# A change to a kernel

A Trainium2 kernel in raw Bass. Each change is traced through the code before it is run; then its result is given, and at the end why.

## The inputs

From the reference program:

~~~python
D_MODEL = 1024
BATCH = 1
SEQ = 512
DEPTH = 1
DEC_BATCH = 1
DEC_SEQ = 1024
PAST_LEN = 128
GRID_W = 64
HEAD_DIM = 64
N_Q_HEADS = 8
N_KV_HEADS = 2
Q_PER_KV = N_Q_HEADS // N_KV_HEADS
ATTN_WIDTH = N_Q_HEADS * HEAD_DIM
KV_WIDTH = N_KV_HEADS * HEAD_DIM
POOL_WINDOWS = (2, 4, 8, 16)
N_POOL_GROUPS = len(POOL_WINDOWS)
POOL_WIDTH = D_MODEL - ATTN_WIDTH
POOL_GROUP_DIM = POOL_WIDTH // N_POOL_GROUPS
MIX_WIDTH = ATTN_WIDTH + POOL_WIDTH
IN_WIDTH = ATTN_WIDTH + 2 * KV_WIDTH + POOL_WIDTH
D_FF = 4 * D_MODEL
Q_BLOCK = 128
ROPE_THETA = 10000.0
EPS = 1e-6
kernel_name = "hymba_attn_pool_encoder"
_drawn_inputs = setup_inputs
def setup_inputs(seed: int = 0) -> dict:
    key = jax.random.key(seed)
    ks = jax.random.split(key, 13)
    f32 = jnp.float32
    def nrm(k, shape, scale):
        return jax.random.normal(k, shape, f32) * scale
    return {
        "x_prompt": nrm(ks[0], (BATCH, SEQ, D_MODEL), 1.0),
        "x_sample": nrm(ks[1], (DEC_BATCH, DEC_SEQ, D_MODEL), 1.0),
        "norm1_g": 1.0 + nrm(ks[2], (DEPTH, D_MODEL), 0.05),
        "w_in": nrm(ks[3], (DEPTH, D_MODEL, IN_WIDTH), D_MODEL ** -0.5),
        "q_norm_g": 1.0 + nrm(ks[4], (DEPTH, HEAD_DIM), 0.05),
        "k_norm_g": 1.0 + nrm(ks[5], (DEPTH, HEAD_DIM), 0.05),
        "w_pool": nrm(ks[6], (DEPTH, N_POOL_GROUPS, POOL_GROUP_DIM, POOL_GROUP_DIM), POOL_GROUP_DIM ** -0.5),
        "pool_scale": 1.0 + nrm(ks[7], (DEPTH, POOL_WIDTH), 0.1),
        "w_out": nrm(ks[8], (DEPTH, MIX_WIDTH, D_MODEL), MIX_WIDTH ** -0.5),
        "norm2_g": 1.0 + nrm(ks[9], (DEPTH, D_MODEL), 0.05),
        "w_up": nrm(ks[10], (DEPTH, D_MODEL, D_FF), D_MODEL ** -0.5),
        "w_down": nrm(ks[11], (DEPTH, D_FF, D_MODEL), D_FF ** -0.5),
    }
def setup_inputs(seed=0):
    import zlib
    import numpy as np
    out = dict(_drawn_inputs(seed))
    spreads = {}
    factors = {'q_norm_g': 8.0, 'k_norm_g': 8.0}
    for name, (base, spread) in spreads.items():
        noise = np.random.default_rng([zlib.crc32(name.encode()), seed]).standard_normal(out[name].shape)
        drawn = base * np.exp(spread * noise) if base else spread * noise
        out[name] = __import__('jax').numpy.asarray(drawn.astype(out[name].dtype))
    for name, factor in factors.items():
        out[name] = (out[name] * factor).astype(out[name].dtype)
    return out
~~~

## The kernel

This version passes the check below. Parts that the changes do not touch are left out, as marked.

~~~python
from contextlib import ExitStack
import numpy as np
import concourse.bass as bass
from concourse import mybir
ALU = mybir.AluOpType
ACT = mybir.ActivationFunctionType
AX = mybir.AxisListType
F32 = mybir.dt.float32
F32R = mybir.dt.float32r
P = 128
D = 1024
KT = D // P
HEAD = 64
NQ, NKV = 8, 2
NQK = NQ + NKV
ATT = NQ * HEAD
QKW = NQK * HEAD
QKVW = ATT + 2 * NKV * HEAD
# ... lines 19 to 22 left out
T = SEQ_P + SEQ_S
TT = T // P
NB = T // 512
FF = 4 * D
FC = 256
FT = FC // P
# ... lines 29 to 35 left out
SEQS = ((0, SEQ_P), (SEQ_P, SEQ_S))
UP0 = (0, SEQ_P + 2 * PAD)
UPW = T + 4 * PAD
def hybrid_layer(nc, x, g1, w_in, gqk, w_pool, pool_scale, w_out, g2, w_up, w_down,
                 ident_d, rope_d, edge_d, y):
    with ExitStack() as ctx:
# ... lines 42 to 51 left out
        ssqk = at("ssqk", 864, [NQK])
        rsqk = at("rsqk", 928, [NQK])
# ... lines 54 to 58 left out
        msqk = at("msqk", 1184, [NQK])
        epsx = at("epsx", 1248, [1])
        epsqk = at("epsqk", 1280, [NQK])
# ... lines 62 to 73 left out
        R = X + 24576 + 4 * GROUPS * UPW
# ... lines 75 to 77 left out
        S = R + 43008
# ... lines 79 to 115 left out
        wdhi = at("wdhi", R2 + 49152, [FT, D], F32R)
        wdlo = at("wdlo", R2 + 57344, [FT, D], F32R)
        hid_hi = at("hid_hi", C, [3, FT, 512], F32R)
        hid_lo = at("hid_lo", C + 12288, [3, FT, 512], F32R)
# ... lines 120 to 122 left out
        wdraw = at("wdraw", C + 49152, [FT, D])
# ... lines 124 to 150 left out
        u_done = sem("u_done")
        u_saved = sem("u_saved")
        qk_copied = sem("qk_copied")
        qk_squared = sem("qk_squared")
        v_hi = sem("v_hi")
        v_lo = sem("v_lo")
        qk_summed = sem("qk_summed")
        msqk_done = sem("msqk_done")
        rsqk_done = sem("rsqk_done")
        qn_done = sem("qn_done")
        qg_done = sem("qg_done")
        cos_done = sem("cos_done")
        sin_done = sem("sin_done")
        rope_done = sem("rope_done")
        qkT_done = sem("qkT_done")
        qkT_saved = sem("qkT_saved")
# ... lines 167 to 203 left out
        x2_done = sem("x2_done")
# ... lines 205 to 208 left out
        xs2_done = sem("xs2_done")
        xT2_done = sem("xT2_done")
        h2_hi = sem("h2_hi")
        h2_lo = sem("h2_lo")
        y_in = [sem(f"y_in{b}") for b in range(NB)]
        wu_in = sem("wu_in")
        wd_in = sem("wd_in")
        wu_hi = sem("wu_hi")
        wu_lo = sem("wu_lo")
        wd_hi = sem("wd_hi")
        wd_lo = sem("wd_lo")
        up_done = sem("up_done")
        relu_done = sem("relu_done")
        sq_done = sem("sq_done")
        hid_hi_done = sem("hid_hi_done")
        hid_lo_done = sem("hid_lo_done")
# ... lines 225 to 230 stand in the diff
            def __init__(self, n):
                self.n = n
                self.start, self.len = SEQS[n]
                self.per = 1 if n == 0 else 4
                self.tiles = 1024 // self.len
                self.halves = 2 if n == 0 else 1
                self.kts = self.len // P
            def job(self, pair, idx):
                return NQ // 2 * self.n + pair * self.per + idx
            def turn(self, pair, idx, k):
# ... lines 241 to 292 left out
        def unit_columns(m):
            g, b = m // NB, m % NB
# ... lines 295 to 299 left out
        def _(sp):
# ... lines 301 to 310 left out
                if k == 4:
                    load_x(2, 0)
            for k in (0, KT // 2):
                sp.dma_start(wraw[:, k:k + KT // 2, QKVW:],
                             w_in[k * P:(k + KT // 2) * P, QKVW:].rearrange("(k p) n -> p k n", p=P)
                             ).then_inc(w_u_in[k // (KT // 2)], 16)
            load_x(3, 1)
            sp.dma_start(gqkb[:], gqk.partition_broadcast(P)).then_inc(gqk_in, 16)
            sp.dma_start(rope[:, 0], rope_d[0]).then_inc(rope_in[0], 16)
            sp.dma_start(rope[:, 1], rope_d[1]).then_inc(rope_in[1], 16)
# ... lines 321 to 328 stand in the diff
                for i in range(2):
                    load_x(h * 2 + i, i)
                    load_rope(h * 2 + i - 2, i)
            load_rope(TT - 2, 0)
            load_rope(TT - 1, 1)
            def double_k(seg, kv):
                a, b = kv * 64, (1 - kv) * 64
                for ready, kx in ((k_hi, KA[seg]), (k_lo, KB[seg])):
                    sp.wait_ge(ready, seg * NKV + kv + 1)
                    sp.dma_start(kx[b:b + 64, kv].bitcast(F32), kx[a:a + 64, kv].bitcast(F32)
# ... lines 339 to 346 stand in the diff
            def move_out(s, pair, idx, half):
                n = s.out(pair, idx, half)
                a, b = half * 64, (1 - half) * 64
                sp.wait_ge(o_copied, n + 1)
                sp.dma_start(o_part[a:a + 64], o_full[b:b + 64, half]).then_inc(o_moved[half], 16)
            for pair in range(NQ // 2):
                if pair < NKV:
                    double_k(1, pair)
                for half in range(2):
                    move_out(seqs[0], pair, 0, half)
# ... lines 357 to 360 left out
                if idx == 2:
                    sp.wait_ge(s_done, seqs[1].group(NQ // 2, 0, 0))
                    sp.dma_start(woraw[:, 4:], wo[:, 4:]).then_inc(wo_in[1], 16)
                move_out(seqs[1], NQ // 2 - 1, idx, idx % 2)
            sp.dma_start(g2b[:], g2.partition_broadcast(P)).then_inc(g2_in, 16)
            sp.wait_ge(wo_hi, KT)
            sp.wait_ge(wo_lo, KT)
            for i in range(2):
                sp.dma_start(x2in[:, i], x[i * P:(i + 1) * P]).then_inc(x2_in[i], 16)
            sp.dma_start(wuraw[:], w_up[0]).then_inc(wu_in, 16)
# ... lines 371 to 391 stand in the diff
            reload(1)
            reload(2)
            with sp.Fori(1, NCH) as c:
                sp.wait_ge(wu_hi, c)
                sp.wait_ge(wu_lo, c)
                sp.dma_start(wuraw[:], w_up[bass.ds(c, 1)].rearrange("a p k f -> (a p) k f")).then_inc(wu_in, 16)
                sp.wait_ge(wd_hi, c)
                sp.wait_ge(wd_lo, c)
                sp.dma_start(wdraw[:], w_down[bass.ds(c * FC, FC)].rearrange("(f p) n -> p f n", p=P)
                             ).then_inc(wd_in, 16)
            for b in range(NB - 1):
                sp.wait_ge(acc_done, (NCH - 1) * TT + 4 * (b + 1))
                sp.dma_start(y[b * 512:(b + 1) * 512].rearrange("(t p) n -> p t n", p=P),
                             yacc[:, 4 * b:4 * b + 4]).then_inc(y_out, 16)
            for t in range(TT - 4, TT):
                sp.wait_ge(acc_done, (NCH - 1) * TT + t + 1)
                sp.dma_start(y[t * P:(t + 1) * P], yacc[:, t]).then_inc(y_out, 16)
# ... lines 409 to 414 stand in the diff
                return pe.matmul(out, w_lo, m_hi, start=False, stop=stop)
            def transpose_x(t):
                pe.wait_ge(xs_done, t + 1)
                pe.wait_ge(hT_lo, t)
                for k in range(KT):
                    mm = pe.transpose(psw[:, k * P:(k + 1) * P], xs[:, k * P:(k + 1) * P], ident[:])
                mm.then_inc(xT_done, 1)
# ... lines 422 to 431 stand in the diff
                        mm = three(out, hThi[buf][:, k, tok:tok + P], hTlo[buf][:, k, tok:tok + P],
# ... lines 433 to 439 stand in the diff
                    c0 = QKVW + g * P
                    for k in range(KT):
                        mm = three(ps[:, 4 + g // 2, (g % 2) * 256:(g % 2) * 256 + 256],
                                   wihi[:, k, c0:c0 + P], wilo[:, k, c0:c0 + P],
# ... lines 444 to 451 stand in the diff
                mm.then_inc(qkT_done, 1)
            def project_block(n, last):
                for i in range(4):
                    t = n * 4 + i
                    project_qkv(t, i)
                    if not (last and i >= 2):
                        transpose_x(t + 2)
                    if i % 2:
                        def between(g):
                            if g == 2:
# ... lines 462 to 485 left out
            def transpose_p(s, pair, idx, k):
# ... lines 487 to 491 left out
                for qt in range(4):
                    u, c0 = (qt, 0) if s.n else (2 * half + qt // 2, (qt % 2) * 512)
                    c0 += (k % s.kts) * P
                    mm = pe.transpose(ps[:, 4 + k % 3, qt * P:(qt + 1) * P],
                                      prob[s.parity(pair, idx)][:, u, c0:c0 + P], ident[:])
# ... lines 497 to 525 left out
                        parts = [scores, values] if (k + 1) % s.kts else [values, scores]
                        for part in parts:
                            if part is values:
                                values(s, pair, idx, k)
                            elif scored_in(s, pair, idx, k):
                                scores(*scored_in(s, pair, idx, k))
                        if last and idx == 3:
                            if k == 0:
                                map_pool(0)
                            map_pool(k + 1)
            def first_scores(u):
# ... lines 537 to 544 stand in the diff
            transpose_x(1)
            with pe.Fori(0, NB - 1) as n:
# ... lines 547 to 554 stand in the diff
            scores(seqs[0], 1, 0, 2)
            for pair in range(NQ // 2):
                attend(seqs[0], pair)
            with pe.Fori(0, NQ // 2 - 1) as pair:
                attend(seqs[1], pair)
            attend(seqs[1], NQ // 2 - 1, True)
            for m in range(9, GROUPS * NB):
                map_pool(m)
# ... lines 563 to 569 stand in the diff
                    for c in (chi, clo):
                        for h in range(2):
                            pe.matmul(ps[:, 2 * i + h], c[:, i, k], wohi[:, k, h * 512:(h + 1) * 512],
                                      start=(k == 0 and c is chi), stop=False)
                for k in range(KT):
                    if isinstance(t, int) and t == 0:
                        pe.wait_ge(wo_lo, k + 1)
                    for h in range(2):
                        mm = pe.matmul(ps[:, 2 * i + h], chi[:, i, k], wolo[:, k, h * 512:(h + 1) * 512],
# ... lines 579 to 586 stand in the diff
            project_out(0, 0)
            with pe.Fori(0, TT // 2 - 1) as h2:
                t = h2 * 2 + 1
                for i in range(2):
                    project_out(t + i, (1 + i) % 2)
                    transpose_x2(t + i - 1)
# ... lines 593 to 599 stand in the diff
                    n = (c * NB + b) * FT + f
                    if not isinstance(n, int) or n >= 2:
                        pe.wait_ge(relu_done, n - 1)
                    for k in range(KT):
                        mm = three(ps[:, 6 + f], wuhi[:, k, f * P:(f + 1) * P], wulo[:, k, f * P:(f + 1) * P],
                                   h2hi[:, k, b * 512:(b + 1) * 512], h2lo[:, k, b * 512:(b + 1) * 512],
                                   k == 0, k == KT - 1)
                    mm.then_inc(up_done, 1)
# ... lines 608 to 614 stand in the diff
                    n = c * TT + t
                    if not isinstance(n, int) or n >= 3:
                        pe.wait_ge(acc_done, n - 2)
                    tok = (t % 4) * P
                    for h in range(2):
                        for f in range(FT):
                            mm = three(ps[:, 2 * (t % 3) + h],
                                       hid_hi[:, b, f, tok:tok + P], hid_lo[:, b, f, tok:tok + P],
                                       wdhi[:, f, h * 512:(h + 1) * 512], wdlo[:, f, h * 512:(h + 1) * 512],
                                       f == 0, f == FT - 1)
                    mm.then_inc(down_done, 1)
            def mlp_chunk(c, between=None):
                up_block(c, 0, between)
                up_block(c, 1)
                down_block(c, 0)
                up_block(c, 2)
                down_block(c, 1)
                down_block(c, 2)
            mlp_chunk(0, lambda: transpose_x2(TT - 1))
            with pe.Fori(1, NCH) as c:
# ... lines 635 to 640 stand in the diff
                act.wait_ge(x_in[i], 16 * (t // 2) + 16)
                act.wait_ge(msx_done, t)
                act.wait_ge(ssx_done, t)
                act.activation(junk[:], xin[:, i], ACT.Square, scale=D ** -0.5, accum_out=ssx[:]).then_inc(ssx_done, 1)
            def split_hT(t, i):
                act.wait_ge(xT_done, t + 1)
                copy(hThi[i // 2][:, :, (i % 2) * P:(i % 2) * P + P],
                     psw[:, 0:D].rearrange("p (k c) -> p k c", k=KT)).then_inc(hT_hi, 1)
            def split_wi(k):
                act.wait_ge(w_in_in[k], 16)
                copy(wihi[:, k, 0:QKVW], wraw[:, k, 0:QKVW]).then_inc(wi_hi, 1)
            def split_wi_u(k):
# ... lines 653 to 659 stand in the diff
            split_wi(0)
            square_x(1, 1)
            split_hT(0, 0)
            for k in range(1, 3):
                split_wi(k)
            split_hT(1, 1)
            for k in range(3, 6):
                split_wi(k)
            square_x(2, 0)
            for k in range(6, KT):
                split_wi(k)
            for k in range(KT):
# ... lines 672 to 678 stand in the diff
            def split_q(s, pair, idx, unit):
                j = s.job(pair, idx)
                half = s.half_of(idx, unit * s.kts)
                a, c0 = half * 64, s.start + idx // 2 * 512
                if not isinstance(j, int) or j >= 2:
                    act.wait_ge(s_done, GRP * (j - 1))
                if isinstance(j, int) and j == 0 and unit == 0:
                    act.wait_ge(xT_done, TT)
                copy(Qs[a:a + 64, 2 * s.parity(pair, idx) + unit], QT[a:a + 64, bass.ds(pair, 1), c0:c0 + 512]
                     .rearrange("p a c -> p (a c)")).then_inc(q_hi, 1)
            def exps(s, pair, idx, u):
                act.wait_ge(max_done, s.group(pair, idx, u) + 1)
                b = s.parity(pair, idx)
                for h in range(s.tiles):
                    c0, q = h * s.len, u * s.tiles + h
                    ins = act.activation(prob[b][:, u, c0:c0 + s.len],
                                         psw[:, (u % 2) * 1024 + c0:(u % 2) * 1024 + c0 + s.len],
                                         ACT.Exp, bias=nmax[:, b, q:q + 1], accum_out=rsum[:, b, q:q + 1])
                ins.then_inc(exp_done, 1)
            def project_block(n, last):
# ... lines 699 to 713 stand in the diff
                    if last and i == 1:
                        split_k(0, 0)
                        split_k(0, 1)
                        for unit in range(2):
                            split_q(seqs[0], 0, 0, unit)
# ... lines 719 to 725 stand in the diff
                        split_q(seqs[0], 1, 0, 1)
# ... lines 727 to 733 stand in the diff
            with act.Fori(0, NB - 1) as n:
                project_block(n, False)
            project_block(NB - 1, True)
            def split_p(s, pair, idx, k):
                act.wait_ge(pT_done, s.turn(pair, idx, k) + 1)
                copy(pThi[:, k % 4], ps[:, 4 + k % 3]).then_inc(pT_hi, 1)
            def copy_out(s, pair, idx, half):
                n = s.out(pair, idx, half * (s.n == 0))
                last = s.kts * (half + 1) if s.n == 0 else STEPS
                act.wait_ge(pv_done, s.turn(pair, idx, last))
# ... lines 744 to 750 left out
            def split_d(m):
                g, b, c0 = unit_columns(m)
# ... lines 753 to 756 left out
                copy(dhi[:, m % 4], up[:, g, c0:c0 + 512]).then_inc(d_hi, 1)
# ... lines 758 to 765 left out
            def attend(s, pair, last=False):
                for idx in range(s.per):
                    for k in range(STEPS):
# ... lines 769 to 778 left out
                            split_p(*transposed_in(s, pair, idx, k))
                        if k % s.kts == s.kts - 1:
                            copy_out(s, pair, idx, s.half_of(idx, k))
                        if exped_in(s, pair, idx, k):
                            exps(*exped_in(s, pair, idx, k))
                        if q_split_in(s, pair, idx, k):
                            split_q(*q_split_in(s, pair, idx, k))
                        if last and idx == 2 and k % 2 == 0:
                            split_d(k // 2)
                        if last and idx == 1 and k == 6:
# ... lines 789 to 795 stand in the diff
            split_p(seqs[0], 0, 0, 1)
            exps(seqs[0], 1, 0, 1)
            for pair in range(NQ // 2):
                attend(seqs[0], pair)
            with act.Fori(0, NQ // 2 - 1) as pair:
                attend(seqs[1], pair)
            attend(seqs[1], NQ // 2 - 1, True)
            split_d(11)
            save_z(9)
            def split_c(t, i):
                if not isinstance(t, int) or t >= 2:
# ... lines 807 to 813 stand in the diff
            def split_h2(t):
                act.wait_ge(xT2_done, t + 1)
                copy(h2hi[:, :, bass.ds(t * P, P)], psw[:, 2048:3072].rearrange("p (k c) -> p k c", k=KT)
                     ).then_inc(h2_hi, 1)
            def split_wu(c):
                act.wait_ge(wu_in, 16 * c + 16)
                act.wait_ge(up_done, FT * NB * c)
                copy(wuhi[:], wuraw[:]).then_inc(wu_hi, 1)
            act.wait_ge(z_act, GROUPS)
            split_c(0, 0)
# ... lines 824 to 826 left out
            act.wait_ge(z_dve, GROUPS * NB - GROUPS)
# ... lines 828 to 830 left out
            with act.Fori(0, TT // 2 - 1) as h2:
                t = h2 * 2 + 1
                for i in range(2):
                    split_c(t + i + 1, i % 2)
                    square_x2(t + i, (1 + i) % 2)
                    split_h2(t + i - 1)
            square_x2(TT - 1, 1)
            split_h2(TT - 2)
            split_h2(TT - 1)
            def hidden(c, b):
# ... lines 841 to 855 stand in the diff
                if not last:
                    split_wu(c + 1)
            act.wait_ge(ss2_done, TT)
            with act.Fori(0, NCH - 1) as c:
                mlp_chunk(c, False)
# ... lines 861 to 866 stand in the diff
                dve.wait_ge(rsx_done, t + 1)
                dve.wait_ge(xT_done, t)
                dve.scalar_tensor_tensor(xs[:], xin[:, i], rsx[:, 0:1], g1b[:], ALU.mult, ALU.mult
                                         ).then_inc(xs_done, 1)
            def split_hT(t, i):
                dve.wait_ge(hT_hi, t + 1)
                c0 = (i % 2) * P
                minus(hTlo[i // 2][:, :, c0:c0 + P], psw[:, 0:D].rearrange("p (k c) -> p k c", k=KT),
                      hThi[i // 2][:, :, c0:c0 + P]).then_inc(hT_lo, 1)
            def split_wi(k):
# ... lines 877 to 895 left out
            def split_k(seg, kv):
                c0, n = SEQS[seg]
                a = kv * 64
                dve.wait_ge(k_hi, seg * NKV + kv + 1)
                minus(KB[seg][a:a + 64, kv], QT[a:a + 64, 4, c0:c0 + n], KA[seg][a:a + 64, kv]
# ... lines 901 to 910 left out
                                  AX.X, ALU.max, negate=True).then_inc(max_done, 1)
            def inverses(s, pair, idx, u):
                b, q0, q1 = s.parity(pair, idx), u * s.tiles, (u + 1) * s.tiles
                dve.wait_ge(exp_done, s.group(pair, idx, u) + 1)
                dve.reciprocal(rinv[:, b, q0:q1], rsum[:, b, q0:q1]).then_inc(inv_done, 1)
            def project_block(n, last):
                for i in range(4):
                    t = n * 4 + i
                    dve.wait_ge(v_hi, t + 1)
                    minus(V[:, bass.ds(t, 1), :, HEAD:].rearrange("p a v d -> p (a v) d"),
# ... lines 921 to 927 stand in the diff
                    if not (last and i >= 1):
                        scale_x(t + 3, (i + 3) % 2)
                    if last and i == 1:
                        split_k(0, 0)
                        split_k(0, 1)
                        split_q(0, 0)
                        split_q(0, 1)
# ... lines 935 to 955 stand in the diff
            project_block(NB - 1, True)
            def group_values(pair, part):
                k0, k1 = part * 4, part * 4 + 4
                t0 = SEQS[1][0] // P
                dve.tensor_copy(Vg[:, k0:k1], V[:, t0 + k0:t0 + k1, bass.ds(pair_kv(pair), 1), :]
                                .rearrange("p t a d -> p t (a d)").bitcast(F32)).then_inc(vg_done, 1)
            def split_p(s, pair, idx, k):
                dve.wait_ge(pT_hi, s.turn(pair, idx, k) + 1)
                minus(pTlo[:, k % 4], ps[:, 4 + k % 3], pThi[:, k % 4]).then_inc(pT_lo, 1)
            def save_z(m):
# ... lines 966 to 1027 left out
            def residual(t, i):
                dve.wait_ge(out_done, t + 1)
                dve.wait_ge(x2_in[i], 16 * (t // 2) + 16)
                dve.tensor_tensor(x2in[:, i], x2in[:, i], psw[:, i * 1024:(i + 1) * 1024], ALU.add
                                  ).then_inc(x2_done, 1)
            def scale_x2(t, i):
                dve.wait_ge(rs2_done, t + 1)
                dve.wait_ge(xT2_done, t)
                dve.scalar_tensor_tensor(xs2[:], x2in[:, i], rsx[:, 0:1], g2b[:], ALU.mult, ALU.mult
                                         ).then_inc(xs2_done, 1)
            def split_h2(t):
                dve.wait_ge(h2_hi, t + 1)
                minus(h2lo[:, :, bass.ds(t * P, P)], psw[:, 2048:3072].rearrange("p (k c) -> p k c", k=KT),
                      h2hi[:, :, bass.ds(t * P, P)]).then_inc(h2_lo, 1)
# ... lines 1042 to 1061 left out
                for i in range(2):
                    split_c(t + i + 1, i % 2)
                    residual(t + i, (1 + i) % 2)
                    split_h2(t + i - 1)
                    scale_x2(t + i, (1 + i) % 2)
            residual(TT - 1, 1)
            split_h2(TT - 2)
            scale_x2(TT - 1, 1)
            split_h2(TT - 1)
            def hidden(c, b):
# ... lines 1072 to 1086 stand in the diff
                hidden(c, 0)
                dve.wait_ge(wd_hi, c + 1)
                minus(wdlo[:], wdraw[:], wdhi[:]).then_inc(wd_lo, 1)
                hidden(c, 1)
                accumulate(c, 0)
                hidden(c, 2)
                accumulate(c, 1)
                if not last:
                    split_wu(c + 1)
                accumulate(c, 2)
            with dve.Fori(0, NCH - 1) as c:
                mlp_chunk(c, False)
# ... lines 1099 to 1104 stand in the diff
            pool.wait_ge(mexp_set, 1)
            def rsqrt_mean(out, tmp, total, eps, started, done, n):
                pool.tensor_tensor(tmp, total, eps, ALU.add).then_inc(started, 1)
                pool.wait_ge(started, n + 1)
                pool.tensor_tensor(out, tmp, mexp[:, 0:tmp.shape[1]], ALU.pow).then_inc(done, 1)
            def norm_x(t):
                pool.wait_ge(ssx_done, t + 1)
                pool.wait_ge(xs_done, t)
                rsqrt_mean(rsx[:], msx[:], ssx[:], epsx[:], msx_done, rsx_done, t)
            norm_x(0)
            norm_x(1)
            norm_x(2)
            pool.wait_ge(gqk_in, 16)
            pool.tensor_scalar(gqkb[:, 0:NQ], gqkb[:, 0:NQ], SCALE, 1.0, ALU.mult, ALU.mult
                               ).then_inc(gq_scaled, 1)
            pool.memset(up[:], 0.0).then_inc(pads, 1)
            def project_block(n, last):
                for i in range(4):
# ... lines 1123 to 1134 stand in the diff
                    for to in range(2):
                        ins = pool.tensor_tensor(o4[:, :, :, to], q4[:, :, :, 1 - to],
                                                 sn[:, :, to].unsqueeze(1).to_broadcast([P, NQK, 2, HEAD // 4]),
                                                 ALU.mult)
                    ins.then_inc(sin_done, 1)
            with pool.Fori(0, NB - 1) as n:
                project_block(n, False)
            project_block(NB - 1, True)
            steps = [(s, g, m) for s in range(2) for g in range(GROUPS) for m in range(g + 2)]
            def window_step(k):
# ... lines 1145 to 1162 left out
                c0 = pool_pos(s)
                pool.tensor_tensor(up[:, g, c0:c0 + n], sums, up[:, g, c0:c0 + n], ALU.subtract
# ... lines 1165 to 1182 left out
            def split_q(s, pair, idx, normalized):
                a, b = idx % 2 * 64, (1 - idx % 2) * 64
                c0, m = s.start + idx // 2 * 512, s.out(pair, idx, 0) - NQ + 1
# ... lines 1186 to 1189 left out
                pool.tensor_tensor(Qs[b:b + 64, 2 * (idx % 2)], QT[a:a + 64, pair, c0:c0 + 512],
                                   Qs[a:a + 64, 2 * (idx % 2)].bitcast(F32), ALU.subtract).then_inc(q_lo[1], 1)
                pool.wait_ge(q_lo[1], m)
            def add_out(n, normalized):
                half = n % 2
                pair, c0 = (n // 2, 0) if n < NQ else ((n - NQ) // 4, SEQS[1][0] + (n - NQ) % 4 // 2 * 512)
# ... lines 1196 to 1199 left out
                if n >= OUTS - 2:
                    pool.wait_ge(d_lo, GROUPS * NB)
                pool.wait_ge(o_copied, n + 1)
                pool.wait_ge(o_moved[half], 16 * (n // 2 + 1))
                pool.tensor_tensor(concat[a:a + 64, pair, c0:c0 + 512], o_full[a:a + 64, half],
                                   o_part[a:a + 64], ALU.add).then_inc(o_saved, 1)
                pool.wait_ge(o_saved, n + 1)
            def split_d(m):
                _, _, c0 = unit_columns(m)
                g = m // NB
                pool.wait_ge(d_hi, m + 1)
                pool.tensor_tensor(dlo[:, m % 4], up[:, g, c0:c0 + 512], dhi[:, m % 4].bitcast(F32),
                                   ALU.subtract).then_inc(d_lo, 1)
            for u in range(GRP):
# ... lines 1214 to 1221 stand in the diff
                        nxt, nxt2, nxt3 = (later_job(s, pair, idx, a) for a in (1, 2, 3))
                        n, g = s.out(pair, idx, 0), s.group(pair, idx, 0)
                        if nxt:
                            normalize(*nxt, 1)
                            normalize(*nxt, 2)
                        if n and n < OUTS - 1:
                            add_out(n - 1, min(g + GRP + 3, GROUPS_ALL))
                        if nxt:
                            normalize(*nxt, 3)
                        if nxt3 and nxt3[0].n:
# ... lines 1232 to 1235 left out
                        if nxt2:
                            normalize(*nxt2, 0)
                        elif nxt:
                            for m in range(4):
                                split_d(m)
                        if s.n == 0:
                            add_out(n, g + 2 * GRP + 1)
            for m in range(4, GROUPS * NB):
                split_d(m)
            add_out(OUTS - 2, GROUPS_ALL)
# ... lines 1246 to 1252 stand in the diff
def rope_tables():
    f32 = np.float32
    n_freq = HEAD // 4
    inv = (f32(THETA) ** (-np.arange(n_freq, dtype=f32) / f32(n_freq))).astype(f32)
    out = []
    for _, n in SEQS:
        pos = np.arange(n)
        ids = np.stack([pos // GRID_W, pos % GRID_W], 1).astype(f32)
        ang = (ids[:, :, None] * inv).astype(f32)
        c, s = np.cos(ang), np.sin(ang)
# ... lines 1263 to 1303 left out
~~~

## The check

Each version is built for the chip and then run in the instruction-level simulator with its race detector on. The run must end, and the outputs must be finite and agree with the reference within bounds. A version can fail by a data race, a semaphore race, a deadlock, NaN or inf, wrong values, a read of memory that it has not written, or a refusal by the build. The simulator fills memory that was never written with NaN and refuses most reads of bytes that still belong to an earlier tile. The race detector takes semaphore waits and drains, with what follows from them, as order. Queue order serves between TensorE's matmuls and transposes, except in the row-tile case below; on another engine it does not order a compute instruction's write after an earlier compute instruction's read, whatever the distance. It also counts as data races, when nothing orders them, two engines on one PSUM bank and 32-partition quadrant, reads included; two matmuls from different row tiles of one tiling mode into one bank and quadrant; and two Pool instructions in which different Q7 cores both read or both write the same 16 partitions, the cores being counted from each operand's start partition. A wait on an engine's compute instruction covers its earlier compute instructions. Most reads of SBUF or PSUM bytes last written under another tensor's name are refused, padding included.

## Change 1, to the kernel above

~~~diff
--- before.py
+++ after.py
@@ -225,6 +225,7 @@
         down_done = sem("down_done")
         acc_done = sem("acc_done")
         y_out = sem("y_out")
+        FIRST = 1
         block = ctx.enter_context(nc.Block())
         STEPS, GRP = 8, 4
         class Seq:
@@ -321,8 +322,8 @@
             sp.dma_start(edge[:], edge_d).then_inc(pool_in, 16)
             sp.dma_start(pscale[:], pool_scale).then_inc(pool_in, 16)
             def load_rope(t, i):
-                sp.wait_ge(cos_done, t - 1)
-                sp.wait_ge(sin_done, t - 1)
+                sp.wait_ge(cos_done, FIRST + t - 1)
+                sp.wait_ge(sin_done, FIRST + t - 1)
                 sp.dma_start(rope[:, i], rope_d[bass.ds(t, 1)].rearrange("a p c h -> (a p) c h")
                              ).then_inc(rope_in[i], 16)
             with sp.Fori(2, TT // 2) as h:
@@ -339,8 +340,8 @@
                                  ).then_inc(k_dup[seg], 16)
             double_k(0, 0)
             double_k(0, 1)
-            sp.wait_ge(u_done, TT // 2)
-            sp.wait_ge(qkT_saved, TT)
+            sp.wait_ge(u_done, FIRST + TT // 2)
+            sp.wait_ge(qkT_saved, FIRST + TT)
             wo = w_out.rearrange("(k p) n -> p k n", p=P)
             sp.dma_start(wp_raw[:], w_pool.rearrange("g c e -> c g e")).then_inc(wp_in, 16)
             sp.dma_start(woraw[:, 0:4], wo[:, 0:4]).then_inc(wo_in[0], 16)
@@ -371,21 +372,21 @@
             with sp.Fori(0, TT // 2 - 1) as h:
                 t = h * 2
                 for i in range(2):
-                    sp.wait_ge(x2_done, t + i + 1)
+                    sp.wait_ge(x2_done, FIRST + t + i + 1)
                     sp.dma_start(y[bass.ds((t + i) * P, P)], x2in[:, i]).then_inc(x2_stored[i], 16)
                 for i in range(2):
                     sp.wait_ge(x2_stored[i], t * 8 + 16)
-                    sp.wait_ge(xs2_done, t + i + 1)
+                    sp.wait_ge(xs2_done, FIRST + t + i + 1)
                     sp.dma_start(x2in[:, i], x[bass.ds((t + i + 2) * P, P)]).then_inc(x2_in[i], 16)
             for i in range(2):
-                sp.wait_ge(x2_done, TT - 1 + i)
+                sp.wait_ge(x2_done, FIRST + TT - 1 + i)
                 sp.dma_start(y[(TT - 2 + i) * P:(TT - 1 + i) * P], x2in[:, i]).then_inc(x2_stored[i], 16)
             def reload(b):
                 sp.dma_start(yacc[:, 4 * b:4 * b + 4],
                              y[b * 512:(b + 1) * 512].rearrange("(t p) n -> p t n", p=P)).then_inc(y_in[b], 16)
             sp.wait_ge(out_done, TT)
             reload(0)
-            sp.wait_ge(xs2_done, TT)
+            sp.wait_ge(xs2_done, FIRST + TT)
             sp.wait_ge(x2_stored[0], 8 * TT)
             sp.wait_ge(x2_stored[1], 8 * TT)
             sp.dma_start(wdraw[:], w_down[0:FC].rearrange("(f p) n -> p f n", p=P)).then_inc(wd_in, 16)
@@ -409,6 +410,8 @@
             sp.wait_ge(y_out, 16 * (NB - 1 + 4))
         @block.tensor
         def _(pe):
+            for count in (u_done, down_done, qkT_done):
+                pe.sem_inc(count, FIRST)
             def three(out, w_hi, w_lo, m_hi, m_lo, start, stop):
                 pe.matmul(out, w_hi, m_hi, start=start, stop=False)
                 pe.matmul(out, w_hi, m_lo, start=False, stop=False)
@@ -422,10 +425,10 @@
             def project_qkv(t, i):
                 buf, tok = i // 2, (i % 2) * P
                 pe.wait_ge(hT_lo, t + 1)
-                pe.wait_ge(qk_copied, t)
+                pe.wait_ge(qk_copied, FIRST + t)
                 for out, c0, c1 in ((ps[:, 2, :], 0, 512), (ps[:, 3, 0:QKVW - 512], 512, QKVW)):
                     if c0:
-                        pe.wait_ge(v_lo, t)
+                        pe.wait_ge(v_lo, FIRST + t)
                     for k in range(KT):
                         if i == 0 and c0 == 0:
                             pe.wait_ge(wi_lo, k + 1)
@@ -433,7 +436,7 @@
                                    wihi[:, k, c0:c1], wilo[:, k, c0:c1], k == 0, k == KT - 1)
                 mm.then_inc(qkv_done, 1)
             def project_u(p, buf, between):
-                pe.wait_ge(u_saved, p)
+                pe.wait_ge(u_saved, FIRST + p)
                 pe.wait_ge(wi_u_lo, KT)
                 for g in range(GROUPS):
                     between(g)
@@ -444,8 +447,8 @@
                                    hThi[buf][:, k, :], hTlo[buf][:, k, :], k == 0, k == KT - 1)
                 mm.then_inc(u_done, 1)
             def transpose_qk(t, i):
-                pe.wait_ge(rope_done, t + 1)
-                pe.wait_ge(qkT_saved, t)
+                pe.wait_ge(rope_done, FIRST + t + 1)
+                pe.wait_ge(qkT_saved, FIRST + t)
                 for j in range(5):
                     mm = pe.transpose(psw[:, 3072 + j * P:3072 + (j + 1) * P],
                                       roped[:, i % 2, 2 * j:2 * j + 2].rearrange("p h d -> p (h d)"), ident[:])
@@ -537,8 +540,8 @@
                 if u == 0:
                     pe.wait_ge(hT_lo, TT)
                 if u == 1:
-                    pe.wait_ge(qk_copied, TT)
-                    pe.wait_ge(v_lo, TT)
+                    pe.wait_ge(qk_copied, FIRST + TT)
+                    pe.wait_ge(v_lo, FIRST + TT)
                 scores(seqs[0], 0, 0, u)
             pe.wait_ge(ident_in, 16)
             transpose_x(0)
@@ -547,8 +550,8 @@
                 project_block(n, False)
             project_block(NB - 1, True)
             scores(seqs[0], 1, 0, 0)
-            pe.wait_ge(u_saved, TT // 2)
-            pe.wait_ge(qkT_saved, TT)
+            pe.wait_ge(u_saved, FIRST + TT // 2)
+            pe.wait_ge(qkT_saved, FIRST + TT)
             transpose_p(seqs[0], 0, 0, 0)
             scores(seqs[0], 1, 0, 1)
             transpose_p(seqs[0], 0, 0, 1)
@@ -563,7 +566,7 @@
             def project_out(t, i):
                 pe.wait_ge(c_lo, t + 1)
                 if not isinstance(t, int) or t >= 2:
-                    pe.wait_ge(x2_done, t - 1)
+                    pe.wait_ge(x2_done, FIRST + t - 1)
                 for k in range(KT):
                     if isinstance(t, int) and t == 0:
                         pe.wait_ge(wo_hi, k + 1)
@@ -579,8 +582,8 @@
                                        start=False, stop=(k == KT - 1))
                 mm.then_inc(out_done, 1)
             def transpose_x2(t):
-                pe.wait_ge(xs2_done, t + 1)
-                pe.wait_ge(h2_lo, t)
+                pe.wait_ge(xs2_done, FIRST + t + 1)
+                pe.wait_ge(h2_lo, FIRST + t)
                 for k in range(KT):
                     mm = pe.transpose(psw[:, 2048 + k * P:2048 + (k + 1) * P], xs2[:, k * P:(k + 1) * P], ident[:])
                 mm.then_inc(xT2_done, 1)
@@ -593,7 +596,7 @@
             project_out(TT - 1, 1)
             transpose_x2(TT - 2)
             def up_block(c, b, between=None):
-                pe.wait_ge(h2_lo, 4 * (b + 1))
+                pe.wait_ge(h2_lo, FIRST + 4 * (b + 1))
                 if b == 0:
                     pe.wait_ge(wu_lo, c + 1)
                 for f in range(FT):
@@ -608,7 +611,7 @@
                     if between and f == 0:
                         between()
             def down_block(c, b):
-                pe.wait_ge(hid_lo_done, (c * NB + b + 1) * FT)
+                pe.wait_ge(hid_lo_done, FIRST + (c * NB + b + 1) * FT)
                 if b == 0:
                     pe.wait_ge(wd_lo, c + 1)
                 for t in range(4 * b, 4 * b + 4):
@@ -635,6 +638,8 @@
                 mlp_chunk(c)
         @block.scalar
         def _(act):
+            for count in (qk_copied, u_saved, qkT_saved, hid_hi_done):
+                act.sem_inc(count, FIRST)
             def copy(out, in_, **kw):
                 return act.activation(out, in_, ACT.Copy, **kw)
             def square_x(t, i):
@@ -653,7 +658,7 @@
                 act.wait_ge(w_u_in[k // (KT // 2)], 16)
                 copy(wihi[:, k, QKVW:], wraw[:, k, QKVW:]).then_inc(wi_u_hi, 1)
             def save_qkT(t):
-                act.wait_ge(qkT_done, t + 1)
+                act.wait_ge(qkT_done, FIRST + t + 1)
                 copy(QT[:, :, bass.ds(t * P, P)], psw[:, 3072:3072 + 5 * P].rearrange("p (j c) -> p j c", j=5)
                      ).then_inc(qkT_saved, 1)
             square_x(0, 0)
@@ -672,7 +677,7 @@
                 split_wi_u(k)
             def split_k(seg, kv):
                 c0, n = SEQS[seg]
-                act.wait_ge(qkT_saved, (c0 + n) // P)
+                act.wait_ge(qkT_saved, FIRST + (c0 + n) // P)
                 act.wait_ge(ssx_done, TT)
                 a = kv * 64
                 copy(KA[seg][a:a + 64, kv], QT[a:a + 64, 4, c0:c0 + n]).then_inc(k_hi, 1)
@@ -699,15 +704,15 @@
                 for i in range(4):
                     t = n * 4 + i
                     act.wait_ge(qkv_done, t + 1)
-                    act.wait_ge(qn_done, t)
+                    act.wait_ge(qn_done, FIRST + t)
                     copy(qk[:].rearrange("p h d -> p (h d)"), psw[:, 1024:1024 + QKW]).then_inc(qk_copied, 1)
                     copy(V[:, bass.ds(t, 1), :, 0:HEAD].rearrange("p a v d -> p (a v) d"),
                          ps[:, 3, P:2 * P].rearrange("p (v d) -> p v d", v=NKV)).then_inc(v_hi, 1)
-                    act.wait_ge(qk_copied, t + 1)
-                    act.wait_ge(qk_summed, t)
+                    act.wait_ge(qk_copied, FIRST + t + 1)
+                    act.wait_ge(qk_summed, FIRST + t)
                     act.activation(qksq[:], qk[:], ACT.Square, scale=HEAD ** -0.5).then_inc(qk_squared, 1)
                     if not (last and i >= 2):
-                        act.wait_ge(u_done, n * 2 + i // 2)
+                        act.wait_ge(u_done, FIRST + n * 2 + i // 2)
                         split_hT(t + 2, (i + 2) % 4)
                     if not (last and i >= 1):
                         square_x(t + 3, (i + 3) % 2)
@@ -719,7 +724,7 @@
                     if i % 2:
                         save_qkT(t - 1)
                     if last and i == 3:
-                        act.wait_ge(u_done, TT // 2 - 1)
+                        act.wait_ge(u_done, FIRST + TT // 2 - 1)
                         exps(seqs[0], 0, 0, 0)
                         split_q(seqs[0], 1, 0, 0)
                         exps(seqs[0], 0, 0, 1)
@@ -727,7 +732,7 @@
                         exps(seqs[0], 0, 0, 2)
                     if i % 2:
                         p = n * 2 + i // 2
-                        act.wait_ge(u_done, p + 1)
+                        act.wait_ge(u_done, FIRST + p + 1)
                         copy(up[:, :, bass.ds(p * 256 + PAD + 2 * PAD * ((n + 1) // 2), 256)],
                              psw[:, 2048:3072].rearrange("p (g c) -> p g c", g=GROUPS)).then_inc(u_saved, 1)
                         save_qkT(t)
@@ -789,7 +794,7 @@
                             split_wp()
             exps(seqs[0], 0, 0, 3)
             split_q(seqs[0], 2, 0, 0)
-            act.wait_ge(u_done, TT // 2)
+            act.wait_ge(u_done, FIRST + TT // 2)
             exps(seqs[0], 1, 0, 0)
             split_p(seqs[0], 0, 0, 0)
             split_q(seqs[0], 2, 0, 1)
@@ -807,7 +812,7 @@
                     act.wait_ge(out_done, t - 1)
                 copy(chi[:, i], concat[:, :, bass.ds(t * P, P)]).then_inc(c_hi, 1)
             def square_x2(t, i):
-                act.wait_ge(x2_done, t + 1)
+                act.wait_ge(x2_done, FIRST + t + 1)
                 act.wait_ge(ms2_done, t)
                 act.wait_ge(ss2_done, t)
                 act.activation(junk2[:], x2in[:, i], ACT.Square, scale=D ** -0.5, accum_out=ssx[:]).then_inc(ss2_done, 1)
@@ -841,15 +846,15 @@
                 for f in range(FT):
                     n = (c * NB + b) * FT + f
                     act.wait_ge(up_done, n + 1)
-                    act.wait_ge(sq_done, n)
-                    act.wait_ge(hid_hi_done, n)
+                    act.wait_ge(sq_done, FIRST + n)
+                    act.wait_ge(hid_hi_done, FIRST + n)
                     act.activation(relu[:], ps[:, 6 + f], ACT.Relu).then_inc(relu_done, 1)
                     act.wait_ge(relu_done, n + 1)
                     act.activation(hid_hi[:, b, f], relu[:], ACT.Square).then_inc(hid_hi_done, 1)
             def mlp_chunk(c, last):
                 hidden(c, 0)
                 act.wait_ge(wd_in, 16 * c + 16)
-                act.wait_ge(down_done, TT * c)
+                act.wait_ge(down_done, FIRST + TT * c)
                 copy(wdhi[:], wdraw[:]).then_inc(wd_hi, 1)
                 hidden(c, 1)
                 hidden(c, 2)
@@ -861,6 +866,8 @@
             mlp_chunk(NCH - 1, True)
         @block.vector
         def _(dve):
+            for count in (qk_summed, qn_done, sq_done, v_lo, h2_lo, x2_done, xs2_done, rope_done, cos_done, hid_lo_done):
+                dve.sem_inc(count, FIRST)
             def minus(out, a, b):
                 return dve.tensor_tensor(out, a, b.bitcast(F32), ALU.subtract)
             def scale_x(t, i):
@@ -921,7 +928,7 @@
                           ps[:, 3, P:2 * P].rearrange("p (v d) -> p v d", v=NKV),
                           V[:, bass.ds(t, 1), :, 0:HEAD].rearrange("p a v d -> p (a v) d")).then_inc(v_lo, 1)
                     dve.wait_ge(qk_squared, t + 1)
-                    dve.wait_ge(msqk_done, t)
+                    dve.wait_ge(msqk_done, FIRST + t)
                     dve.tensor_reduce(ssqk[:], qksq[:], AX.X, ALU.add).then_inc(qk_summed, 1)
                     if not (last and i >= 2):
                         split_hT(t + 2, (i + 2) % 4)
@@ -935,21 +942,21 @@
                     if last and i == 3:
                         maxes(seqs[0], 0, 0, 0)
                     dve.wait_ge(rsqk_done, t + 1)
-                    dve.wait_ge(sin_done, t)
+                    dve.wait_ge(sin_done, FIRST + t)
                     dve.tensor_tensor(qn[:], qk[:], rsqk[:].unsqueeze(2).to_broadcast([P, NQK, HEAD]), ALU.mult
                                       ).then_inc(qn_done, 1)
-                    dve.wait_ge(qn_done, t + 1)
+                    dve.wait_ge(qn_done, FIRST + t + 1)
                     dve.tensor_tensor(qn[:], qn[:], gqkb[:], ALU.mult).then_inc(qg_done, 1)
                     if last and i == 3:
                         maxes(seqs[0], 0, 0, 1)
                     dve.wait_ge(qg_done, t + 1)
                     dve.wait_ge(rope_in[i % 2], 16 * (t // 2) + 16)
-                    dve.wait_ge(qkT_done, t - i % 2)
+                    dve.wait_ge(qkT_done, FIRST + t - i % 2)
                     r = roped[:, i % 2]
                     dve.tensor_tensor(r, qn[:], rope[:, i % 2, 0].unsqueeze(1).to_broadcast([P, NQK, HEAD]),
                                       ALU.mult).then_inc(cos_done, 1)
-                    dve.wait_ge(cos_done, t + 1)
-                    dve.wait_ge(sin_done, t + 1)
+                    dve.wait_ge(cos_done, FIRST + t + 1)
+                    dve.wait_ge(sin_done, FIRST + t + 1)
                     dve.tensor_tensor(r, r, qsin[:], ALU.add).then_inc(rope_done, 1)
             with dve.Fori(0, NB - 1) as n:
                 project_block(n, False)
@@ -1072,15 +1079,15 @@
                 for f in range(FT):
                     n = (c * NB + b) * FT + f
                     dve.wait_ge(relu_done, n + 1)
-                    dve.wait_ge(hid_lo_done, n)
+                    dve.wait_ge(hid_lo_done, FIRST + n)
                     dve.tensor_tensor(hsq[:], relu[:], relu[:], ALU.mult).then_inc(sq_done, 1)
-                    dve.wait_ge(sq_done, n + 1)
-                    dve.wait_ge(hid_hi_done, n + 1)
+                    dve.wait_ge(sq_done, FIRST + n + 1)
+                    dve.wait_ge(hid_hi_done, FIRST + n + 1)
                     minus(hid_lo[:, b, f], hsq[:], hid_hi[:, b, f]).then_inc(hid_lo_done, 1)
             def accumulate(c, b):
                 dve.wait_ge(y_in[b], 16)
                 for t in range(4 * b, 4 * b + 4):
-                    dve.wait_ge(down_done, c * TT + t + 1)
+                    dve.wait_ge(down_done, FIRST + c * TT + t + 1)
                     r = (t % 3) * 1024
                     dve.tensor_tensor(yacc[:, t], yacc[:, t], psw[:, r:r + 1024], ALU.add).then_inc(acc_done, 1)
             def mlp_chunk(c, last):
@@ -1099,6 +1106,8 @@
             mlp_chunk(NCH - 1, True)
         @block.gpsimd
         def _(pool):
+            for count in (msqk_done, sin_done):
+                pool.sem_inc(count, FIRST)
             pool.memset(mexp[:], -0.5)
             pool.memset(epsx[:], EPS)
             pool.memset(epsqk[:], EPS).then_inc(mexp_set, 1)
@@ -1123,12 +1132,12 @@
                     t = n * 4 + i
                     if not (last and i >= 1):
                         norm_x(t + 3)
-                    pool.wait_ge(qk_summed, t + 1)
-                    pool.wait_ge(qn_done, t)
+                    pool.wait_ge(qk_summed, FIRST + t + 1)
+                    pool.wait_ge(qn_done, FIRST + t)
                     rsqrt_mean(rsqk[:], msqk[:], ssqk[:], epsqk[:], msqk_done, rsqk_done, t)
                     pool.wait_ge(qg_done, t + 1)
                     pool.wait_ge(rope_in[i % 2], 16 * (t // 2) + 16)
-                    pool.wait_ge(rope_done, t)
+                    pool.wait_ge(rope_done, FIRST + t)
                     q4 = qn[:].rearrange("p h (a s f) -> p h a s f", a=2, s=2)
                     o4 = qsin[:].rearrange("p h (a s f) -> p h a s f", a=2, s=2)
                     sn = rope[:, i % 2, 1].rearrange("p (a s f) -> p a s f", a=2, s=2)
@@ -1214,8 +1223,8 @@
                 normalize(seqs[0], 0, 0, u)
             normalize(seqs[0], 1, 0, 0)
             pool.wait_ge(pool_in, 2 * 16)
-            pool.wait_ge(u_saved, TT // 2)
-            pool.wait_ge(u_done, TT // 2)
+            pool.wait_ge(u_saved, FIRST + TT // 2)
+            pool.wait_ge(u_done, FIRST + TT // 2)
             for s in seqs:
                 for pair in range(NQ // 2):
                     for idx in range(s.per):
@@ -1246,7 +1255,7 @@
             add_out(OUTS - 1, GROUPS_ALL)
             def norm_x2(t):
                 pool.wait_ge(ss2_done, t + 1)
-                pool.wait_ge(xs2_done, t)
+                pool.wait_ge(xs2_done, FIRST + t)
                 rsqrt_mean(rsx[:], msx[:], ssx[:], epsx[:], ms2_done, rs2_done, t)
             with pool.Fori(0, TT) as t:
                 norm_x2(t)
~~~

### Trace

1. Hunks in diff order, no judgement.
- Setup: `FIRST = 1`, a Python constant.
- SP: `load_rope` waits (`cos_done`, `sin_done`); the `u_done`/`qkT_saved` waits before `wp_raw`/`woraw`; `x2_done`, `xs2_done` in the store/reload loop and tail.
- PE: `sem_inc` of `u_done`, `down_done`, `qkT_done`; waits on `qk_copied`, `v_lo`, `u_saved`, `rope_done`, `qkT_saved`, `x2_done`, `xs2_done`, `h2_lo`, `hid_lo_done`.
- ACT: `sem_inc` of `qk_copied`, `u_saved`, `qkT_saved`, `hid_hi_done`; waits on `qkT_done`, `qkT_saved`, `qn_done`, `qk_copied`, `qk_summed`, `u_done`, `x2_done`, `sq_done`, `hid_hi_done`, `down_done`.
- DVE: `sem_inc` of ten counts; waits on `msqk_done`, `sin_done`, `qn_done`, `qkT_done`, `cos_done`, `hid_lo_done`, `sq_done`, `hid_hi_done`, `down_done`.
- Pool: `sem_inc` of `msqk_done`, `sin_done`; waits on `qk_summed`, `qn_done`, `rope_done`, `u_saved`, `u_done`, `xs2_done`.
No buffer, shape or bank changes.

2. The rule each count must follow: it begins one higher, so every wait on it must rise by one. A missed wait is met one increment early. A raised wait on an unraised count would be one late and could block. Both directions need checking.

3. Does every raised count get its extra increment? Waits with `FIRST` name 19 counts: `cos_done`, `sin_done`, `u_done`, `qkT_saved`, `x2_done`, `xs2_done`, `qk_copied`, `v_lo`, `u_saved`, `rope_done`, `h2_lo`, `hid_lo_done`, `qkT_done`, `qn_done`, `qk_summed`, `sq_done`, `hid_hi_done`, `down_done`, `msqk_done`. The four lists hold 3 + 4 + 10 + 2 = 19, the same names. No raised wait lacks its source, so none of these blocks for that reason.

4. Can the bare increment come from a different engine than the later ones? `mm.then_inc(u_done, 1)`, `down_done` and `qkT_done` are on PE; the four ACT counts are on activations; the ten DVE counts on DVE operations; `msqk_done` and `sin_done` on Pool. Each `sem_inc` stands first in its own engine's block, executed before any of that engine's instructions is issued. A wait for `FIRST + 0` needs only that increment, and values then climb in one engine's sequence. No two engines contribute to one count.

5. SP early trips. `load_rope(t, i)` with t = 2 waits for `FIRST + 1` = 2, which is the bare increment plus `cos_done` of tile 0 or 1 in order: one real increment, as before. The last, t = TT - 1 = 11, waits for 11, ten real ones. The `x2_done` tail asks for `FIRST + TT` = 13 at i = 1; there are 12 residuals plus 1. Reachable.

6. DVE rope chain at t = 0: `dve.wait_ge(qn_done, FIRST + t + 1)` = 2, bare 1 plus the first multiplication. `cos_done` and `sin_done` at 2 likewise. In-place addition to `r` is still held by its producers. At t = 11 the values are 13. The chain is intact.

7. MLP: `down_block(0, 0)` waits `hid_lo_done` at `FIRST + 2` = 3, two real halves plus one. `hidden` at n = 0 waits `sq_done` 1 and `hid_hi_done` 1, both bare; n = 1 waits 2, one real. `accumulate` at c = 0, t = 0 waits `down_done` 2, one real group. `relu_done`, `up_done` and `acc_done` are in no list and their waits stay plain. Consistent.

8. Now waits through a parameter, where no count name stands in the wait line. Pool calls `rsqrt_mean(rsqk[:], msqk[:], ssqk[:], epsqk[:], msqk_done, rsqk_done, t)`. Its body is
`pool.tensor_tensor(tmp, total, eps, ALU.add).then_inc(started, 1)`
`pool.wait_ge(started, n + 1)`
`pool.tensor_tensor(out, tmp, mexp[:, 0:tmp.shape[1]], ALU.pow).then_inc(done, 1)`.
Here `started` is `msqk_done` and `n` is t. The body is unchanged. Is the wait still met only by this trip's addition?

9. By hand. t = 0: `pool.sem_inc(msqk_done, 1)` makes the count 1. The addition is issued; the wait asks for 1, already true. The pow can be issued while the addition to `msqk` has not completed. Middle trip t = 5: five earlier additions plus 1 make 6, and the wait asks for 6: true before addition 5 completes. Last, t = 11: count 12, wait 12, again true. On all twelve trips the wait holds nothing.

10. Does another wait between the two close it? The lines before the call, `pool.wait_ge(qk_summed, FIRST + t + 1)` and `pool.wait_ge(qn_done, FIRST + t)`, precede the addition. Nothing else stands between addition and pow. Could Pool queue order serve? The Trainium skill (the GPSIMD reference) says completion gates what waits on an instruction's semaphore but does not hold back the next Pool instruction. Its stale-read warning is about partitions of a different core, and here each core reads its own 16 partitions, so silicon might give right values. The check, however, takes waits and drains as order and, between compute instructions, grants queue order only on TensorE, the row-tile case apart. The write of `msqk` and its read by the pow therefore have nothing that orders them: a read after write on [128, 10] fp32.

11. Are the other two calls hit? `norm_x` passes `msx_done` and `norm_x2` passes `ms2_done`; neither is in a list, so their waits stay exact. Only the qk call is affected.

12. Does the early wait also upset the neighbours? DVE's `dve.wait_ge(msqk_done, FIRST + t)` before rewriting `ssqk` still needs t real additions. The next addition into `msqk` follows `qn_done` of the previous trip, which follows `rsqk_done` of the previous pow, so the reverse hazard is closed. The fault is a single pair per trip.

13. Could it be a semaphore race or a deadlock instead? The increments of `msqk_done` are all Pool's, in one sequence separated by cross-engine chains, so value t + 1 is always reached by the same earlier increment. A wait met early blocks nothing. A read of unwritten `msqk` at t = 0 would need the simulator to execute the pow before the addition's bytes land, while the unordered pair exists on every schedule.

14. Left-out lines (for instance 966 to 1027 and 1042 to 1061) may hold waits on raised counts; they are not guessed at. The printed finding does not depend on them.

15. Weighing: all named waits were moved with their counts, but the one inside `rsqrt_mean`, reached through `started`, was not. It is void from the first tile. Forecast: the race detector reports the Pool addition and pow on `msqk` as unordered, ahead of any value comparison.

Verdict before the run: it fails with a data race (chance of passing: 4 in 100).

### Result

The version failed with a data race.

~~~text
RaceCondition: Single-core race (core 0)
READ(msqk_61) without proper synchronization with prior op WRITE(msqk_61) which is Pool instruction #19, but this READ is only synchronized with Pool instructions through #17.
Prior Instruction I-6023 :  PL TensorTensor wait:S[qn_done]>=R[Pool_tmp_6020] out=[dt.float32@msqk_61_set:[[10, 128], [1, 10]]] in=[dt.float32@ssqk_54_set:[[10, 128], [1, 10]], dt.float32@epsqk_63_set:[[10, 128], [1, 10]]] op=AluOpType.add  update:S[msqk_done]++1
Current Instruction I-6025 :  PL TensorTensor wait:S[msqk_done]>=R[Pool_tmp_6020] out=[dt.float32@rsqk_55_set:[[10, 128], [1, 10]]] in=[dt.float32@msqk_61_set:[[10, 128], [1, 10]], dt.float32@mexp_56_set:[[10, 128], [1, 10]]] op=AluOpType.pow  update:S[rsqk_done]++1
~~~

## Trying a fix

Steps 8 and 9 found this: I-6025, the pow, waits for `msqk_done` at `Pool_tmp_6020`, the same register I-6023 uses for `qn_done` (`FIRST + t`), so that wait omits I-6023's own increment (Pool #19; ordered through #17). The qk call must pass a raised `n`.

~~~diff
--- before.py
+++ after.py
@@ -1135,5 +1135,5 @@
                     pool.wait_ge(qk_summed, FIRST + t + 1)
                     pool.wait_ge(qn_done, FIRST + t)
-                    rsqrt_mean(rsqk[:], msqk[:], ssqk[:], epsqk[:], msqk_done, rsqk_done, t)
+                    rsqrt_mean(rsqk[:], msqk[:], ssqk[:], epsqk[:], msqk_done, rsqk_done, FIRST + t)
                     pool.wait_ge(qg_done, t + 1)
                     pool.wait_ge(rope_in[i % 2], 16 * (t // 2) + 16)
~~~

`n` serves only `pool.wait_ge(started, n + 1)`, so the qk call now waits for `FIRST + t + 1`: 2 at the first tile and 13 at the last, both reachable by the bare increment plus the additions. `msx_done` and `ms2_done` keep exact waits, being unraised. `rsqk_done` is untouched. What remains is a plain wait on a raised count in left-out lines, or a race this one hid; the printed waits show neither. Chance of passing: 91 in 100.

The patched version passed the check.

The run confirms that raising the qk call's wait clears the race, and the whole version passes; the patched version was not run on a chip. The patch cures the fault: the pow again waits for this tile's addition, as before the change. It gives up no part of the change and adds no order the original lacked. The printed lines show no other place to mend.

## Why change 1 failed

The deciding rule is the check's: waits and drains give order, and between compute instructions queue order serves only on TensorE, the row-tile case apart. In the passing kernel `msqk_done` began at 0, so the wait for t + 1 counted this tile's addition.

Whether a chip is harmed is unclear: the Trainium skill's GPSIMD reference describes stale reads across different Q7 cores, and here each core reads back its own partitions.

The trace in hindsight. Steps 8 to 10 decided it and hold. One detail is false: step 5 says the value 2 is "the bare increment plus `cos_done` of tile 0 or 1"; DVE increments in tile order, so it is tile 0's. The patched version's pass settles, for the check, step 14's doubt about waits in left-out lines. Step 10's remark that silicon might give right values was not tested.

To carry over. When a change offsets a semaphore's starting count, follow the semaphore through every helper that takes it as a parameter and recompute the waits there, since a search for its name next to `wait_ge` misses them.
